# Pacing of the split weight loads on the sync queue during the first block's scans

A Trainium2 kernel in raw Bass, reviewed for correctness before it was run.

## The reference

~~~python
import math
import jax, jax.numpy as jnp
from jax import lax
import numpy as np
D_MODEL = 1024
BATCH = 1
SEQ = 512
DEPTH = 1
CTX_LEN = 256
GRID_W = 64
D_MIX = D_MODEL
D_CONV = D_MIX // 2
D_RWKV = D_MIX - D_CONV
RWKV_HEAD = 64
RWKV_HEADS = D_RWKV // RWKV_HEAD
W_LORA = 64
A_LORA = 64
G_LORA = 128
N_DIR = 2
D_FF = ((8 * D_MODEL // 3 + 127) // 128) * 128
PROJ = 3 * D_CONV + 3 * D_RWKV + W_LORA + A_LORA + G_LORA
RMS_EPS = 1e-6
GN_EPS = 64e-5
DECAY_SCALE = math.exp(-0.5)
def rms_norm(x, g):
    xf = x.astype(jnp.float32)
    y = xf * lax.rsqrt(jnp.mean(xf * xf, axis=-1, keepdims=True) + RMS_EPS)
    return (y * g.astype(jnp.float32)).astype(x.dtype)
def modulate(h, shift, scale):
    return h * (1 + scale) + shift
def split_proj(p):
    sizes = (D_CONV, D_CONV, D_CONV, D_RWKV, D_RWKV, D_RWKV, W_LORA, A_LORA, G_LORA)
    idx = [int(i) for i in np.cumsum(sizes)[:-1]]
    return jnp.split(p, idx, axis=-1)
def shortconv1d(u, w):
    up = jnp.pad(u, ((0, 0), (1, 1), (0, 0)))
    return up[:, :-2] * w[0] + up[:, 1:-1] * w[1] + up[:, 2:] * w[2]
def dwconv_grid(u, w, b, rows, cols):
    bsz, t, ch = u.shape
    img = u.reshape(bsz, rows, cols, ch)
    out = lax.conv_general_dilated(img, w[:, :, None, :].astype(u.dtype), (1, 1), "SAME",
                                   dimension_numbers=("NHWC", "HWIO", "NHWC"),
                                   feature_group_count=ch)
    return out.reshape(bsz, t, ch) + b
def to_heads(t):
    return t.astype(jnp.float32).reshape(t.shape[0], t.shape[1], RWKV_HEADS, RWKV_HEAD)
def wkv_scan(state0, r, decay, kk, b, v, k, reverse):
    def step(S, inp):
        r_t, w_t, kk_t, b_t, v_t, k_t = inp
        sa = jnp.einsum("bhvk,bhk->bhv", S, kk_t)
        S = (S * w_t[:, :, None, :] - sa[..., None] * b_t[:, :, None, :]
             + v_t[..., None] * k_t[:, :, None, :])
        return S, jnp.einsum("bhvk,bhk->bhv", S, r_t)
    xs = tuple(jnp.swapaxes(t, 0, 1) for t in (r, decay, kk, b, v, k))
    S, ys = lax.scan(step, state0, xs, reverse=reverse)
    return S, jnp.swapaxes(ys, 0, 1)
def rwkv_scans(r, k, v, w_lo, a_lo, lp, init):
    kk = to_heads(k * lp["k_k"])
    kk = kk * lax.rsqrt(jnp.maximum(jnp.sum(kk * kk, axis=-1, keepdims=True), 1e-24))
    rh, vh = to_heads(r), to_heads(v)
    y_sum = None
    finals = []
    for d in range(N_DIR):
        decay = jnp.exp(-DECAY_SCALE * jax.nn.sigmoid(lp["w0"][d] + jnp.tanh(w_lo) @ lp["w_up"][d]))
        a = jax.nn.sigmoid(lp["a0"][d] + a_lo @ lp["a_up"][d])
        k_d = k * (1 + (a - 1) * lp["k_a"])
        state, y = wkv_scan(init[d], rh, to_heads(decay), kk, kk * to_heads(a), vh, to_heads(k_d),
                            reverse=(d == 1))
        y_sum = y if y_sum is None else y_sum + y
        finals.append(state)
    return y_sum, finals
def rwkv_output(y, r, k, v, g_lo, lp):
    bsz, t = y.shape[:2]
    mu = jnp.mean(y, axis=-1, keepdims=True)
    var = jnp.mean(jnp.square(y - mu), axis=-1, keepdims=True)
    yn = ((y - mu) * lax.rsqrt(var + GN_EPS)).reshape(bsz, t, D_RWKV) * lp["ln_g"] + lp["ln_b"]
    bonus = jnp.sum(to_heads(r) * to_heads(k) * lp["r_k"].astype(jnp.float32), axis=-1, keepdims=True) * to_heads(v)
    gate = jax.nn.sigmoid(g_lo) @ lp["g_up"]
    return ((yn + bonus.reshape(bsz, t, D_RWKV)) * gate).astype(r.dtype)
def mixer_block(h, lp, init, need_output):
    cb, cc, cx, r, k, v, w_lo, a_lo, g_lo = split_proj(h @ lp["w_in"])
    y, finals = rwkv_scans(r, k, v, w_lo, a_lo, lp, init)
    if not need_output:
        return None, finals
    y_conv = cb * shortconv1d(cc * cx, lp["conv_a_w"])
    y_rwkv = rwkv_output(y, r, k, v, g_lo, lp)
    return jnp.concatenate([y_conv, y_rwkv], axis=-1) @ lp["w_out"], finals
def conv_ffn(h, lp, rows, cols):
    gate, val = jnp.split(h @ lp["ffn_w_up"], 2, axis=-1)
    gate = dwconv_grid(gate, lp["ffn_conv_w"], lp["ffn_conv_b"], rows, cols)
    return (jax.nn.silu(gate) * val) @ lp["ffn_w_down"]
def first_inputs(seed: int = 0) -> dict:
    key = jax.random.key(seed)
    ks = jax.random.split(key, 32)
    L, D = DEPTH, D_MODEL
    def nrm(k, shape, s):
        return jax.random.normal(k, shape, jnp.float32) * s
    return {
        "x": nrm(ks[0], (BATCH, SEQ, D), 1.0),
        "c": nrm(ks[1], (BATCH, D), 1.0),
        "ctx": nrm(ks[2], (BATCH, CTX_LEN, D), 1.0),
        "c_ctx": nrm(ks[3], (D,), 1.0),
        "ada_w": nrm(ks[4], (L, D, 6 * D), 0.5 * D ** -0.5),
        "ada_b": nrm(ks[5], (L, 6 * D), 0.01),
        "norm1_g": 1.0 + nrm(ks[6], (L, D), 0.1),
        "norm2_g": 1.0 + nrm(ks[7], (L, D), 0.1),
        "w_in": nrm(ks[8], (L, D, PROJ), D ** -0.5),
        "conv_a_w": nrm(ks[9], (L, 3, D_CONV), 3 ** -0.5),
        "rw_w0": nrm(ks[10], (L, N_DIR, D_RWKV), 0.5),
        "rw_w_up": nrm(ks[11], (L, N_DIR, W_LORA, D_RWKV), 0.5 * W_LORA ** -0.5),
        "rw_a0": nrm(ks[12], (L, N_DIR, D_RWKV), 0.5),
        "rw_a_up": nrm(ks[13], (L, N_DIR, A_LORA, D_RWKV), 0.5 * A_LORA ** -0.5),
        "rw_k_k": 0.85 + nrm(ks[14], (L, D_RWKV), 0.05),
        "rw_k_a": 1.0 + nrm(ks[15], (L, D_RWKV), 0.05),
        "rw_r_k": nrm(ks[16], (L, RWKV_HEADS, RWKV_HEAD), 0.1),
        "rw_g_up": nrm(ks[17], (L, G_LORA, D_RWKV), G_LORA ** -0.5),
        "rw_ln_g": 1.0 + nrm(ks[18], (L, D_RWKV), 0.1),
        "rw_ln_b": nrm(ks[19], (L, D_RWKV), 0.01),
        "w_out": nrm(ks[20], (L, D_MIX, D), D_MIX ** -0.5),
        "ffn_w_up": nrm(ks[21], (L, D, 2 * D_FF), D ** -0.5),
        "ffn_conv_w": nrm(ks[22], (L, 3, 3, D_FF), 1.0 / 3.0),
        "ffn_conv_b": nrm(ks[23], (L, D_FF), 0.01),
        "ffn_w_down": nrm(ks[24], (L, D_FF, D), D_FF ** -0.5),
        "final_g": 1.0 + nrm(ks[25], (D,), 0.1),
    }
def first_block(x, c, ctx, c_ctx, ada_w, ada_b, norm1_g, norm2_g, w_in, conv_a_w,
              rw_w0, rw_w_up, rw_a0, rw_a_up, rw_k_k, rw_k_a, rw_r_k, rw_g_up, rw_ln_g, rw_ln_b,
              w_out, ffn_w_up, ffn_conv_w, ffn_conv_b, ffn_w_down, final_g):
    bsz = x.shape[0]
    rows = x.shape[1] // GRID_W
    zero_state = jnp.zeros((bsz, RWKV_HEADS, RWKV_HEAD, RWKV_HEAD), jnp.float32)
    for l in range(DEPTH):
        last = l == DEPTH - 1
        lp = {
            "w_in": w_in[l], "conv_a_w": conv_a_w[l], "w0": rw_w0[l], "w_up": rw_w_up[l],
            "a0": rw_a0[l], "a_up": rw_a_up[l], "k_k": rw_k_k[l], "k_a": rw_k_a[l],
            "r_k": rw_r_k[l], "g_up": rw_g_up[l], "ln_g": rw_ln_g[l], "ln_b": rw_ln_b[l],
            "w_out": w_out[l], "ffn_w_up": ffn_w_up[l], "ffn_conv_w": ffn_conv_w[l],
            "ffn_conv_b": ffn_conv_b[l], "ffn_w_down": ffn_w_down[l],
        }
        mod = jax.nn.silu(c) @ ada_w[l] + ada_b[l]
        sh1, sc1, g1, sh2, sc2, g2 = [m[:, None, :] for m in jnp.split(mod, 6, axis=-1)]
        csh1, csc1, cg1, csh2, csc2, cg2 = jnp.split(jax.nn.silu(c_ctx) @ ada_w[l] + ada_b[l], 6, axis=-1)
        hc = modulate(rms_norm(ctx, norm1_g[l]), csh1, csc1)
        out_c, ctx_states = mixer_block(hc, lp, (zero_state, zero_state), not last)
        hx = modulate(rms_norm(x, norm1_g[l]), sh1, sc1)
        out_x, _ = mixer_block(hx, lp, ctx_states, True)
        x = x + g1 * out_x
        hx = modulate(rms_norm(x, norm2_g[l]), sh2, sc2)
        x = x + g2 * conv_ffn(hx, lp, rows, GRID_W)
        if not last:
            ctx = ctx + cg1 * out_c
            hc = modulate(rms_norm(ctx, norm2_g[l]), csh2, csc2)
            ctx = ctx + cg2 * conv_ffn(hc, lp, 1, ctx.shape[1])
    return rms_norm(x, final_g)
MIX_WIDTH = D_MODEL
HG_HEADS = 4
HG_DK = 128
HG_DV = 128
HG_KEY_WIDTH = HG_HEADS * HG_DK
HG_VAL_WIDTH = HG_HEADS * HG_DV
HG_CHUNK = 64
ATT_HEADS = 8
ATT_KV_HEADS = 2
ATT_GROUP = ATT_HEADS // ATT_KV_HEADS
ATT_HD = 64
ATT_Q_WIDTH = ATT_HEADS * ATT_HD
ATT_KV_WIDTH = ATT_KV_HEADS * ATT_HD
WINDOW = 128
ATT_BLOCK = 128
HG_COLS = 2 * HG_KEY_WIDTH + 2 * HG_VAL_WIDTH
ATT_COLS = ATT_Q_WIDTH + 2 * ATT_KV_WIDTH
IN_COLS = HG_COLS + ATT_COLS
D_FF_2 = 2816
CONV_W = 3
EPS = 1e-6
def rmsnorm(x, w, eps=EPS):
    xf = x.astype(jnp.float32)
    inv = lax.rsqrt(jnp.mean(xf * xf, axis=-1, keepdims=True) + eps)
    return (xf * inv * w.astype(jnp.float32)).astype(x.dtype)
def hgrn2_chunkwise(q, k, v, log_f):
    B, S, H, DK = q.shape
    DV = v.shape[-1]
    n = S // HG_CHUNK
    def to_chunks(a):
        return a.astype(jnp.float32).reshape(B, n, HG_CHUNK, H, a.shape[-1]).transpose(1, 0, 3, 2, 4)
    qc, kc, vc, gc = to_chunks(q), to_chunks(k), to_chunks(v), to_chunks(log_f)
    causal = jnp.tril(jnp.ones((HG_CHUNK, HG_CHUNK), dtype=bool))[:, :, None]
    def step(state, inp):
        qi, ki, vi, gi = inp
        b = jnp.cumsum(gi, axis=2)
        rel = b[:, :, :, None, :] - b[:, :, None, :, :]
        decay = jnp.exp(jnp.where(causal, rel, -jnp.inf))
        scores = jnp.einsum('bhtk,bhsk,bhtsk->bhts', qi, ki, decay)
        intra = jnp.einsum('bhts,bhsv->bhtv', scores, vi)
        inter = jnp.einsum('bhtk,bhkv->bhtv', qi * jnp.exp(b), state)
        b_last = b[:, :, -1:, :]
        new_state = state * jnp.exp(b_last)[:, :, 0, :, None] + jnp.einsum(
            'bhsk,bhsv->bhkv', ki * jnp.exp(b_last - b), vi)
        return new_state, intra + inter
    state0 = jnp.zeros((B, H, DK, DV), jnp.float32)
    _, out = lax.scan(step, state0, (qc, kc, vc, gc))
    return out.transpose(1, 0, 3, 2, 4).reshape(B, S, H, DV)
def sliding_window_attention_with_sinks(q, k, v, sinks):
    B, S = q.shape[0], q.shape[1]
    nb = S // ATT_BLOCK
    scale = 1.0 / math.sqrt(ATT_HD)
    qb = q.astype(jnp.float32).reshape(B, nb, ATT_BLOCK, ATT_KV_HEADS, ATT_GROUP, ATT_HD)
    def band_keys(a):
        ap = jnp.pad(a.astype(jnp.float32), ((0, 0), (ATT_BLOCK, 0), (0, 0), (0, 0)))
        ap = ap.reshape(B, nb + 1, ATT_BLOCK, ATT_KV_HEADS, ATT_HD)
        return jnp.concatenate([ap[:, :-1], ap[:, 1:]], axis=2)
    kb, vb = band_keys(k), band_keys(v)
    scores = jnp.einsum('bnqhgd,bnkhd->bnhgqk', qb, kb) * scale
    qi = jnp.arange(ATT_BLOCK)[:, None]
    kj = jnp.arange(2 * ATT_BLOCK)[None, :]
    dist = qi + ATT_BLOCK - kj
    band = (dist >= 0) & (dist < WINDOW)
    key_pos = jnp.arange(nb)[:, None] * ATT_BLOCK + jnp.arange(2 * ATT_BLOCK)[None, :] - ATT_BLOCK
    mask = band[None] & (key_pos >= 0)[:, None, :]
    scores = jnp.where(mask[None, :, None, None], scores, -jnp.inf)
    sink = sinks.astype(jnp.float32).reshape(ATT_KV_HEADS, ATT_GROUP)[None, None, :, :, None, None]
    m = jnp.maximum(jnp.max(scores, axis=-1, keepdims=True), sink)
    p = jnp.exp(scores - m)
    denom = jnp.sum(p, axis=-1, keepdims=True) + jnp.exp(sink - m)
    out = jnp.einsum('bnhgqk,bnkhd->bnqhgd', p / denom, vb)
    return out.reshape(B, S, ATT_HEADS * ATT_HD)
def causal_depthwise_conv(a, w, b):
    C = a.shape[-1]
    y = lax.conv_general_dilated(
        a, w[:, None, :].astype(a.dtype), window_strides=(1,), padding=[(CONV_W - 1, 0)],
        dimension_numbers=('NWC', 'WIO', 'NWC'), feature_group_count=C)
    return y + b.astype(a.dtype)
def second_inputs(seed: int = 0) -> dict:
    key = jax.random.key(seed)
    ks = jax.random.split(key, 16)
    f32 = jnp.float32
    nrm = lambda k, shape, s: jax.random.normal(k, shape, f32) * s
    return {
        "x": jax.random.normal(ks[0], (BATCH, SEQ, D_MODEL), f32),
        "norm_mix_w": 1.0 + nrm(ks[1], (DEPTH, D_MODEL), 0.02),
        "w_in": nrm(ks[2], (DEPTH, D_MODEL, IN_COLS), D_MODEL ** -0.5),
        "b_attn": nrm(ks[3], (DEPTH, ATT_COLS), 0.02),
        "lb_logits": nrm(ks[4], (DEPTH + 1, HG_KEY_WIDTH), 0.1),
        "hg_norm_w": 1.0 + nrm(ks[5], (DEPTH, HG_DV), 0.02),
        "sinks": nrm(ks[6], (DEPTH, ATT_HEADS), 0.5),
        "w_out": nrm(ks[7], (DEPTH, MIX_WIDTH, D_MODEL), MIX_WIDTH ** -0.5),
        "norm_ffn_w": 1.0 + nrm(ks[8], (DEPTH, D_MODEL), 0.02),
        "w_gate": nrm(ks[9], (DEPTH, D_MODEL, D_FF_2), D_MODEL ** -0.5),
        "w_up": nrm(ks[10], (DEPTH, D_MODEL, D_FF_2), D_MODEL ** -0.5),
        "conv_w": nrm(ks[11], (DEPTH, CONV_W, D_FF_2), CONV_W ** -0.5),
        "conv_b": nrm(ks[12], (DEPTH, D_FF_2), 0.02),
        "w_down": nrm(ks[13], (DEPTH, D_FF_2, D_MODEL), D_FF_2 ** -0.5),
        "final_norm_w": 1.0 + nrm(ks[14], (D_MODEL,), 0.02),
    }
def second_block(x, norm_mix_w, w_in, b_attn, lb_logits, hg_norm_w, sinks, w_out,
              norm_ffn_w, w_gate, w_up, conv_w, conv_b, w_down, final_norm_w):
    B, S, _ = x.shape
    lb_all = jnp.cumsum(jax.nn.softmax(lb_logits.astype(jnp.float32), axis=0), axis=0)[:DEPTH]
    h = x
    for l in range(DEPTH):
        u = rmsnorm(h, norm_mix_w[l])
        proj = u @ w_in[l]
        hq, hf, hi, hg, att = jnp.split(
            proj, [HG_KEY_WIDTH, 2 * HG_KEY_WIDTH, 2 * HG_KEY_WIDTH + HG_VAL_WIDTH, HG_COLS], axis=-1)
        lb = lb_all[l]
        f = lb + (1.0 - lb) * jax.nn.sigmoid(hf.astype(jnp.float32))
        log_f = jnp.log(f).reshape(B, S, HG_HEADS, HG_DK)
        k_hg = (1.0 - f).reshape(B, S, HG_HEADS, HG_DK)
        q_hg = hq.astype(jnp.float32).reshape(B, S, HG_HEADS, HG_DK) * (HG_DK ** -0.5)
        v_hg = hi.reshape(B, S, HG_HEADS, HG_DV)
        o_hg = hgrn2_chunkwise(q_hg, k_hg, v_hg, log_f)
        o_hg = rmsnorm(o_hg, hg_norm_w[l]).reshape(B, S, HG_VAL_WIDTH)
        o_hg = (o_hg * jax.nn.silu(hg.astype(jnp.float32))).astype(h.dtype)
        att = att + b_attn[l]
        aq, ak, av = jnp.split(att, [ATT_Q_WIDTH, ATT_Q_WIDTH + ATT_KV_WIDTH], axis=-1)
        o_att = sliding_window_attention_with_sinks(
            aq.reshape(B, S, ATT_HEADS, ATT_HD),
            ak.reshape(B, S, ATT_KV_HEADS, ATT_HD),
            av.reshape(B, S, ATT_KV_HEADS, ATT_HD),
            sinks[l]).astype(h.dtype)
        mix = jnp.concatenate([o_hg, o_att], axis=-1)
        h = h + mix @ w_out[l]
        v = rmsnorm(h, norm_ffn_w[l])
        gate = causal_depthwise_conv(v @ w_gate[l], conv_w[l], conv_b[l])
        h = h + (jax.nn.silu(gate) * (v @ w_up[l])) @ w_down[l]
    return rmsnorm(h, final_norm_w)
def setup_inputs(seed=0):
    out = dict(first_inputs(seed))
    for name, value in second_inputs(seed + 1).items():
        if name != "x":
            out[name + "_2"] = value
    return out
def reference(
    x, c, ctx, c_ctx, ada_w, ada_b, norm1_g, norm2_g, w_in, conv_a_w, rw_w0, rw_w_up, rw_a0,
    rw_a_up, rw_k_k, rw_k_a, rw_r_k, rw_g_up, rw_ln_g, rw_ln_b, w_out, ffn_w_up, ffn_conv_w,
    ffn_conv_b, ffn_w_down, final_g, norm_mix_w_2, w_in_2, b_attn_2, lb_logits_2, hg_norm_w_2,
    sinks_2, w_out_2, norm_ffn_w_2, w_gate_2, w_up_2, conv_w_2, conv_b_2, w_down_2,
    final_norm_w_2,
):
    x = first_block(
        x, c, ctx, c_ctx, ada_w, ada_b, norm1_g, norm2_g, w_in, conv_a_w, rw_w0, rw_w_up, rw_a0,
        rw_a_up, rw_k_k, rw_k_a, rw_r_k, rw_g_up, rw_ln_g, rw_ln_b, w_out, ffn_w_up, ffn_conv_w,
        ffn_conv_b, ffn_w_down, final_g,
    )
    return second_block(
        x, norm_mix_w_2, w_in_2, b_attn_2, lb_logits_2, hg_norm_w_2, sinks_2, w_out_2,
        norm_ffn_w_2, w_gate_2, w_up_2, conv_w_2, conv_b_2, w_down_2, final_norm_w_2,
    )
_drawn_inputs = setup_inputs
def setup_inputs(seed=0):
    import zlib
    import numpy as np
    out = dict(_drawn_inputs(seed))
    spreads = {}
    factors = {'ctx': 3.706,
     'c_ctx': 8.0,
     'rw_w_up': 3.573,
     'rw_k_k': 8.0,
     'rw_k_a': 5.677,
     'rw_ln_g': 3.886,
     'rw_ln_b': 8.0,
     'ffn_conv_b': 8.0,
     'b_attn_2': 3.978,
     'hg_norm_w_2': 5.973,
     'sinks_2': 8.0,
     'norm_ffn_w_2': 3.902,
     'conv_b_2': 5.795,
     'final_norm_w_2': 2.865}
    for name, (base, spread) in spreads.items():
        noise = np.random.default_rng([zlib.crc32(name.encode()), seed]).standard_normal(out[name].shape)
        drawn = base * np.exp(spread * noise) if base else spread * noise
        out[name] = __import__('jax').numpy.asarray(drawn.astype(out[name].dtype))
    for name, factor in factors.items():
        out[name] = (out[name] * factor).astype(out[name].dtype)
    return out
~~~

## The kernel before

This version passed the check below.

Parts that the change does not touch are left out, as marked.

~~~python
from contextlib import ExitStack
import numpy as np
import concourse.bass as bass
from concourse import mybir
F32 = mybir.dt.float32
F32R = mybir.dt.float32r
U32 = mybir.dt.uint32
ALU = mybir.AluOpType
ACT = mybir.ActivationFunctionType
AX = mybir.AxisListType
P = 128
D = 1024
KB = D // P
TX = 512
TC = 256
TT = TC + TX
DFF = 2816
FB = DFF // P
HALF = FB // 2
GRID_W = 64
GRID_H = TX // GRID_W
DECAY = float(np.exp(-0.5))
EPS = 1e-6
GN_EPS = 64e-5
HD = 64
L = 64
NJ = 4
NCC, NCX = TC // L, TX // L
NC = NCC + NCX
LEVELS = 6
HC = 128
NH = 4
NB = TX // HC
NQ = 8
HLEV = 7
LOW = 32
NHB = NH * NB
VEC = {}
# ... lines 39 to 45 left out
NVEC = _n
CON = {}
# ... lines 48 to 52 left out
NCON = _n
AT_LEVEL = CON["maskw"][0]
NFIRST = CON["maskw"][0]
NLEVEL = 6 * LOW
def constants():
# ... lines 58 to 92 left out
    c[:, NCON:] = np.tile(level.transpose(2, 0, 1).reshape(LOW, NLEVEL), (P // LOW, 1))
# ... lines 94 to 99 left out
RING = 2
STAGES = (("ADA1", 8, 1), ("W_IN", 8, 2), ("W_INB", 1, 3), ("W_INC", 4, 4), ("ADA2", 16, 1), ("W_OUT", 4, 2),
          ("UP1", FB, 2), ("DOWN1", 16, 1), ("W_IN2", 11, 2), ("W_OUT2", 4, 2), ("UP2", FB, 2), ("DOWN2", 16, 1))
SLOT, DONE = {}, []
# ... lines 104 to 110 left out
PARTS = 4
PACED = range(SLOT["ADA2"] + 2, SLOT["W_OUT"] + 2)
LANDED, _count = [], [0, 0]
for _g in range(_g):
    if _g >= SLOT["W_IN"]:
        _count[_g % 2] += PARTS if _g in PACED else 1
    LANDED.append(_count[_g % 2])
WHOLE = ("ADA1", "ADA2")
PIECE, FREED = {}, []
# ... lines 120 to 139 left out
def two_blocks(nc, xT, ctxT, vec, con, band, w8, w11, lora, gup, outT):
    with ExitStack() as ctx:
        def sb(name, shape, dt=F32):
            return ctx.enter_context(nc.sbuf_tensor(name, shape, dt))
        s = {}
        def sem(*names):
            for name in names:
                s[name] = ctx.enter_context(nc.semaphore(name))
        banks = [ctx.enter_context(nc.psum_tensor(f"bank{b}", [P, 512], F32)) for b in range(8)]
# ... lines 149 to 158 left out
        NARENA = 41792
        def overlay(name, at, dt, *shape):
            assert at + int(np.prod(shape)) <= NARENA
            with nc.sbuf_tensor(f"{name}_from", [P, at], F32) if at else ExitStack():
                with nc.sbuf_tensor(name, [P, *shape], dt) as a:
# ... lines 164 to 254 left out
        NSUM = 5
# ... lines 256 to 263 left out
        stat_wide = Area(0, x[:, :, :].rearrange("p k t -> p (k t)")).take(TT // P, 2 * NJ * HD)
        v_x = xa.take(NCX, 2, NJ, L)
        v_c = px[:, 4:8].rearrange("p c (e j t) -> p c e j t", e=2, j=NJ)
        stat = rstd_c[:, 8:8 + 2 * NJ * (TT // P)].rearrange("p (b h) -> p b h", h=2 * NJ)
        AS, AV = Area(at_scan), Area(4 * TT)
        class Scan:
            def __init__(self):
                self.S = AS.take(2, NJ, HD)
                self.w6 = AS.take(NJ, L)
                self.Y1 = AS.take(NJ, L)
                self.pe = AS.take(NJ, L + 1)
            def rest(self, d):
                A = AS if d else AV
                if d:
                    self.ktrt = A.take(3, NJ, 2 * L)
                self.at_nk = A.at
                self.nk = A.take(2, 2, NJ, 2 * L)
                if not d:
                    self.ktrt = A.take(3, NJ, 2 * L)
                self.cum = [rstd[:, NJ * L * d:NJ * L * d + NJ * L].rearrange("p (j t) -> p j t", j=NJ), AS.take(NJ, L)]
                self.bk = AS.take(NJ, 2, L)
                self.X, self.Y = (AS.take(NJ, L) for _ in range(2))
                self.gu = A.take(NJ, L)
                self.w = AS.take(NJ, 32)
                self.tok = AS.take(NJ, 2, L)
                self.plast = AS.take(4, NJ)
        scans = [Scan(), Scan()]
        assert AS.at <= at_up
        for d, sc in enumerate(scans):
            sc.rest(d)
        at_late = scans[1].at_nk + NJ * 4 * L
        up = [Area(at_late).take(4, P), scans[1].ktrt[:, 2]]
        rkr = Area(at_late + NJ * 4 * L).take(4, TX)
        state_pad = [gates[:, d, 1, 0:2] for d in range(2)]
        nk_third = [gates[:, d, 0, 0:NCC].rearrange("p n j t -> p (n j t)").rearrange(
            "p (e j t) -> p e j t", e=2, j=NJ) for d in range(2)]
        unka = AS.take(NJ)
        ada_row2 = AS.take(4, P)
        assert AV.at <= 9 * TT
        A3 = Area(staged + 6144)
        yst_wide, yc, ysq, y_free, y_free2, y_free3, y_rwkv = (A3.take(4, TX) for _ in range(7))
        yst_wide = yst_wide.rearrange("p b (j t) -> p b j t", j=NJ)
        yst = rstd_c[:, 8:8 + 8 * NJ].rearrange("p (b j h) -> p b j h", b=4, j=NJ)
        gate_gain = rT
        y_means = [banks[b] for b in (0, 3, 4, 7)]
        gate_banks = [banks[b] for b in (1, 5, 2, 6)]
        assert (staged, A3.at) == (at_n, at_s + 7 * 4 * TX)
        A4 = Area(0, ffn_sb)
        pad = [A4.take(GRID_H + 2, GRID_W + 2) for _ in range(2)]
        pad1 = [a.rearrange("p y x -> p (y x)")[:, 0:TX + 2] for a in pad]
        conv = [A4.take(TX) for _ in range(2)]
        silu = [A4.take(TX) for _ in range(2)]
        tap_w = [A4.take(10) for _ in range(2)]
        h_2 = Area(at_h).take(KB, TX)
        A5 = Area(0)
        qh, kh, vv, g2, aq = (A5.take(4, TX) for _ in range(5))
        ak, av = A5.take(TX), A5.take(TX)
        S_2, S_3 = A5.take(NH, HC), A5.take(NH, HC)
        assert A5.at == at_z
        Z = [A5.take(NHB * HC) for _ in range(2)]
        cum = A5.take(4, TX)
        sT, qe = A5.take(4, TX), A5.take(4, TX)
        assert A5.at == at_h
        S_in = [None, Area(at_w + 2 * KB * P).take(NH, HC), S_2, S_3]
        A6 = Area(at_mix)
        v_tok2, k_tok2 = A6.take(4, TX), A6.take(4, TX)
        diag = A6.take(NHB * LOW)
        band_sb = A6.take(2 * HC)
        vat = A6.take(NB, HC)
        lbv, oml = A6.take(4), A6.take(4)
        e_last, st2 = A6.take(NH, NB), A6.take(NHB)
        small = [[A6.take(4) for _ in range(5)] for _ in range(4)]
        hreset = diag
        og, sqg = vv, Area(at_z + NHB * HC).take(4, TX)
        pp = [Area(1024 * u).take(2, 2, 2 * HC) for u in range(4)]
        pT = [Area(at_z + 2 * NHB * HC + 1024 * u).take(2, 2, 2, HC) for u in range(2)]
        MIXED = (4, 5, 0, 1, 2, 3, 6, 7)
        MIX_HIGH = 5 * KB
        root_banks = [banks[b] for b in (3, 2, 0, 3)]
        def flat2(a):
            return a.rearrange("p h t -> p (h t)")
        def blocks16(a, t=HC):
            return a.rearrange("p (b t) -> p b t", t=t)
        def keys_of(i):
            return slice(0 if i else HC, 2 * HC)
        sem("x_in", "ctx_in", "vec_in", "con_in", "lora_in", *(f"ada_in{g}" for g in range(KB)), "slot_in0", "slot_in1")
        sem("product", "taken")
        sem("silu_c", "ada_row", "ada_turned", "mod", "squares", "square_sum", "mean_sq", "root", "root_mm", "sq_acc", "normed")
        sem("w_hi", "w_lo", "pair_half", "w_part", "h_f", "h_hi", "act_hi", "act_lo")
        sem("silu_pad", "head_sq", "head_sum", "head_rec", "head_root", "low_tanh", "conv_ready", "presets", "val_out",
            "z_mm", "gate", "pre_mm", "pre_out")
        sem("y_mean", "y_centred", "y_root_mm", "g_sig", "gate_mm", "gate_gain", "gate_bonus", "mixed")
        per_scan = ("cum", "pe", "einv", "kt", "rt", "bh", "kd", "kh", "nk_mm", "nk", "tok_mm", "tok", "Sp",
                    "gu_mm", "gu", "ds_mm", "S", "y_mm", "y_out", "nx_mm", "w", "dx_mm", "X", "Y1", "Y")
        for d in range(2):
            sem(*(f"{n}{d}" for n in per_scan))
        sem("pad_S")
        sem("pads_clean", "gate_in", "first_tap", "conv", "silu", "val_free")
        sem("masks_in", "lb", "forget", "cum_f", "cum_scan", "keys_hg", "g_silu", "pads2")
        sem("h_d", "h_e", "h_z", "h_mm", "h_s", "h_t", "h_ec", "h_qe", "h_v_mm", "h_v", "h_k_mm", "h_k", "h_ds", "h_S",
            "h_o_mm", "h_o", "h_r_mm", "h_n")
        sem("a_s_mm", "a_ds", "a_p", "a_es", "a_pn", "a_v_mm", "a_v", "a_t_mm", "a_t", "a_o_mm", "a_o")
        sem("mix2", "out")
        sem("dve_step", "act_step", "pool_step")
        class Steps:
            def __init__(self, eng, name):
                self.eng, self.sem, self.n, self.per, self.i = eng, s[name], 0, 0, 0
            def do(self, ins):
                ins.then_inc(self.sem, 1)
                self.n += 1
            def last(self, but=0):
                self.eng.wait_ge(self.sem, self.n - but + self.per * self.i)
            def loop(self, i, per):
                self.i, self.per, self.at = i, per, self.n
            def end(self, turns):
                assert self.n - self.at == self.per, (self.n - self.at, self.per)
                self.n = self.at + self.per * turns
                self.per = self.i = 0
        def slot_view(g, blocks=2 * KB):
            return ring[:, g % 2, 0:blocks * P].rearrange("p (k m) -> p k m", m=P)
        def slot_ready(eng, g, i):
            eng.wait_ge(s[f"slot_in{g % 2}"], 16 * LANDED[g] + 16 * i)
        PARTED = {"W_OUT": 0, "UP1": 1, "W_IN2": 2, "W_OUT2": 3}
        HALF_K = (slice(0, KB // 2), slice(KB // 2, KB))
        def place(d, n):
            if n < NCC:
                return n * L if d == 0 else TC - L - n * L
            return TC + (n - NCC) * L if d == 0 else TT - L - (n - NCC) * L
        def side(a, l, e):
            return a.rearrange("p (b e s) -> p b e s", e=2, s=1 << l - 1)[:, :, e, :]
        def sides(a, l, e):
            return a.rearrange("p j (b e s) -> p (j b) e s", e=2, s=1 << l - 1)[:, :, e, :]
        HALVES = (slice(0, HD), slice(HD, P))
        def head(r):
            return r.start // HD
        def across(r):
            return HALVES[1 - head(r)]
        def values(d, n):
            c = place(d, n) // L
            return v_c[:, c] if c < NCC else v_x[:, c - NCC]
        def keys_at(d, q):
            if q < NCC or q % 2:
                return scans[d].bk
            return kT[:, :, 2 * L * d:2 * L * d + 2 * L].rearrange("p j (e t) -> p j e t", e=2)
        def scores_at(d, q):
            if q < NCC:
                return scans[d].nk[:, q % 2]
            return scans[d].nk[:, (q + 2) % 3] if (q + 2) % 3 < 2 else nk_third[d]
        def keys_made(d, q):
            return gates[:, d, 0, place(d, q - 1) // L] if q else scans[0].tok[:, 2 * d:2 * d + 2].rearrange("p j e t -> p (j e) t")
        def value_bank(c):
            return banks[(6, 7, 2, 3)[(c + 1) % 4]]
        def met(n):
            return NCC - 1 - n if n < NCC else 2 * NCC + NCX - 1 - n
        bank = [banks[0:4], banks[4:8]]
        def four(b, at, w, of=None):
            return b[:, at:at + NJ * (of or w)].rearrange("p (j t) -> p j t", j=NJ)[:, :, 0:w]
        st, table_at = rstd_c[:, 0:8], rstd_c[:, 8:9]
        sums_a = [banks[4 + b][:, 0:1] for b in range(4)]
        sums_x = [banks[b][:, 0:1] for b in range(4)]
        sums_b = [banks[2][:, 0:1], banks[3][:, 0:1], banks[0][:, 0:1], banks[2][:, 1:2]]
        rr = rstd[:, :]
        FIRST = SLOT["W_IN"]
        TAKEN_IN = 35
        block = ctx.enter_context(nc.Block())
        @block.sync
        def _(sp):
            def load(g, i, src, at, used):
                if used is not None:
                    sp.wait_ge(s[used[0]], used[1])
                if src is w8:
                    to = ring[:, g % 2, :].rearrange("p (c n) -> p c n", c=2)
                    ap = w8[bass.ds(2 * at + 4 * i, 2)].rearrange("c p n -> p c n")
                else:
                    to = ring[:, g % 2, 0:HALF * P]
                    ap = w11[bass.ds(at + 2 * i, 1)].rearrange("c p n -> p (c n)")
                sp.dma_start(to, ap).then_inc(s[f"slot_in{g % 2}"], 16)
            def load_stage(name, src, at, begun=0):
                g = SLOT[name]
                _, n, per = next(st for st in STAGES if st[0] == name)
                for u in range(begun, min(2, n)):
                    load(g + u, 0, src, at + u, FREED[g + u - 2] if g > FIRST else None)
                if n > 3:
                    with sp.Fori(1, n // 2) as i:
                        for u in range(2):
                            by, n0 = FREED[g + u]
                            step = FREED[g + u + 2][1] - n0
                            load(g + u, i, src, at + u, (by, n0 - step + step * i))
                if n > 2 and n % 2:
                    load(g, n // 2, src, at, FREED[g + n - 3])
            def pace(m, u, e):
                if m < NCC - 2:
                    return m, 2 * (3 + 2 * u) + e
                return (m, 2 * 5 + e) if u == 0 else (m + 1, 2 * 2 + e)
            def load_paced(g, at, m, u):
                sp.wait_ge(s["product"], DONE[g - 2])
                to = ring[:, g % 2, :].rearrange("p (c n) -> p c n", c=2)
                for e in range(PARTS):
                    step, l = pace(m, u, e)
                    sp.wait_ge(s[("nx_mm0", "dx_mm0")[l % 2]], 5 * step + l // 2 - 1)
                    c, half = e // 2, slice(KB * P // 2 * (e % 2), KB * P // 2 * (e % 2 + 1))
                    sp.dma_start(to[:, c, half], w8[2 * at + c][:, half]).then_inc(s[f"slot_in{g % 2}"], 16)
            sp.dma_start(v[:, :], vec).then_inc(s["vec_in"], 16)
            def load_ada(first, last):
                for g in range(first, last):
                    sp.dma_start(ada_w[g].rearrange("p e k m -> p e (k m)"),
                                 w8[0:2 * KB].rearrange("(e k) p n -> p e k n", e=2)[:, :, g]).then_inc(s[f"ada_in{g}"], 16)
            sp.dma_start(k_[:, 0:NFIRST], con[:, 0:NFIRST]).then_inc(s["con_in"], 16)
            sp.dma_start(x[:, :, :], xT).then_inc(s["x_in"], 16)
            load_ada(0, 1)
            load(FIRST, 0, w8, 8, None)
            load_ada(1, KB)
            sp.dma_start(ctx_sb, ctxT).then_inc(s["ctx_in"], 16)
            load_stage("W_IN", w8, 8, 1)
            sp.dma_start(k_[:, NFIRST:NCON], con[:, NFIRST:NCON]).then_inc(s["masks_in"], 16)
            sp.wait_ge(s["product"], DONE[SLOT["W_IN"] - 1])
            for k, r in enumerate(HALVES):
                for d in range(2):
                    sp.dma_start(up[d][r].rearrange("p j t -> p (j t)"),
                                 lora[r].rearrange("p (d k n) -> p d k n", d=2, k=2)[:, d, k]).then_inc(s["lora_in"], 16)
            load_stage("W_INB", w8, 16)
            load_stage("W_INC", w8, 17)
            g = SLOT["ADA2"]
            for u in range(2):
                load(g + u, 0, w8, 21 + u, FREED[g + u - 2])
            for m in range(8):
                for u in range(2):
                    g = PACED[2 * m + u]
                    load_paced(g, 21 + g - SLOT["ADA2"], m, u)
            sp.wait_ge(s["bh0"], 2 * NCC)
            sp.dma_start(gup_sb, gup).then_inc(s["lora_in"], 16)
            load_stage("W_OUT", w8, 37, 2)
            load_stage("UP1", w8, 41)
            load_stage("DOWN1", w11, 0)
            for n, slot in enumerate((2, 3, 0, 1, 4, 5, 10, 8, 9, 6, 7)):
                g = SLOT["W_IN2"] + n
                load(g, 0, w8, 63 + slot, FREED[g - 2])
                if n == 3:
                    sp.dma_start(band_sb, band[:, 1, :]).then_inc(s["masks_in"], 16)
                    sp.dma_start(k_[:, AT_LEVEL:AT_LEVEL + NLEVEL], con[:, NCON:]).then_inc(s["masks_in"], 16)
            load_stage("W_OUT2", w8, 74)
            load_stage("UP2", w8, 78)
            load_stage("DOWN2", w11, 16)
            for k in range(0, KB, 2):
                sp.wait_ge(s["normed"], 8 * KB + k)
                sp.dma_start(outT[:, k:k + 2], x[:, k:k + 2, :]).then_inc(s["out"], 16)
            sp.wait_ge(s["out"], 16 * KB // 2)
        @block.tensor
        def _(pe):
            mm = nc.tensor.matmul
            def narrow(out, w, moving, **flags):
                for c in range(0, P, 32):
                    last = mm(out[c:c + 32], w[:, c:c + 32], moving, tile_position=(0, c), **flags)
                return last
            def ada_rows(w, out):
                for k in range(2):
                    for q in range(4):
                        last = mm(out[32 * q:32 * q + 32, :].rearrange("r (c m) -> r c m", c=2), siluc[:, 2 * q + k, :],
                                  w[:, :, 2 * q + k, :], start=k == 0, stop=k == 1, tile_position=(0, 32 * q))
                last.then_inc(s["product"], 1)
            def ada_sums(g):
                pe.wait_ge(s["ada_row"], g + 1)
                for e in range(2):
                    at = 2 * P * (g % 2) + P * e
                    last = narrow(banks[4 + g % 4][:, 2 * P + 2 * e:2 * P + 2 * e + 2], ada_row[:, g // 2, at:at + P], quarters,
                                  start=True, stop=True)
                last.then_inc(s["ada_turned"], 1)
            def sum_squares(sq, sums, count, first=0):
                for k in range(first, KB):
                    pe.wait_ge(s["squares"], count + k + 1)
                    last = blocks_summed(sums, sq[:, k, :], k == first, k == KB - 1 and not first)
                return last
            def blocks_summed(sums, src, first, last):
                for b, to in enumerate(sums):
                    ins = narrow(to, src[:, P * b:P * b + P], ones[:, 0:1], start=first, stop=last)
                return ins
            def sum_rest(acc, count):
                pe.wait_ge(s["sq_acc"], 1 + count)
                blocks_summed(sums_a, acc, True, False)
            def sum_last(sq, count):
                pe.wait_ge(s["squares"], count)
                blocks_summed(sums_a, sq, False, True).then_inc(s["square_sum"], 1)
            def root_spread(bank, at, blocks=4):
                for b in range(blocks):
                    last = nc.tensor.transpose(bank[:, P * b:P * b + P], st[:, at + b:at + b + 1].broadcast_to([P, P]), ident)
                last.then_inc(s["root_mm"], 1)
            def of_block(a, k):
                return a[k // 4][:, k % 4, :] if isinstance(a, list) else a[:, k, :]
            def split_product(out, w, n, hi, lo, k0, first, last, when=None, second=None):
                for k in range(n):
                    if when is not None:
                        pe.wait_ge(s[when[0]], when[1] + k + 1)
                    if second is not None and k == KB // 2:
                        pe.wait_ge(s["w_lo"], second)
                    for m, (a, b) in enumerate(((0, lo), (1, hi), (0, hi))):
                        ins = mm(out, w[:, a, k, :], of_block(b, k0 + k),
                                 start=first and k == 0 and m == 0, stop=last and k == n - 1 and m == 2)
                ins.then_inc(s["product"], 1)
            def paired_block(outs, ws, hi, lo, normed, k, parted=True):
                pe.wait_ge(s["normed"], normed + k + 1)
                for c, (out, w) in enumerate(zip(outs, ws)):
                    for m, (a, b) in enumerate(((0, lo), (1, hi), (0, hi))):
                        ins = mm(out, w[:, a, k, :], of_block(b, k), start=k == 0 and m == 0,
                                 stop=k == KB - 1 and m == 2)
                    if k == KB - 1:
                        ins.then_inc(s["product"], 1)
                    elif parted and c == 0 and k == KB // 2 - 1:
                        ins.then_inc(s["pair_half"], 1)
            def paired_product(outs, ws, hi, lo, normed):
                for k in range(KB):
                    paired_block(outs, ws, hi, lo, normed, k)
            def part_ready(name, n):
                pe.wait_ge(s["w_part"], 2 * PARTED[name] + 2)
                return n
            def stage(name, prods, taken, normed=None, before_last=None, base=0, begun=False, between=None, freed=None):
                n0 = PIECE[name]
                n = next(st[1] for st in STAGES if st[0] == name)
                q = len(prods)
                def body(i, u):
                    start = isinstance(i, int) and i == 0
                    if start and u == 0 and begun:
                        return
                    if start and u == 0 and normed is not None:
                        pe.wait_ge(s["w_lo"], n0 + 2)
                        if taken > 1:
                            pe.wait_ge(s["taken"], taken)
                        paired_product([banks[c][:, 0:t] for c, (_, _, t) in enumerate(prods)], w_of[name],
                                       *prods[0][1], normed)
                        return
                    for c, (blk, (hi, lo), t) in enumerate(prods):
                        second = None
                        if start and (u, c) == (1, 0) and name in PARTED:
                            second = part_ready(name, n0 + 3)
                        else:
                            pe.wait_ge(s["w_lo"], 4 * i + n0 + 2 * u + blk + 1)
                        if not start:
                            pe.wait_ge(s["taken"], 2 * q * i + taken + q * u + c + 1 - 2 * q)
                        elif freed and u == 0:
                            pe.wait_ge(s["taken"], min(freed + c, taken))
                        if between and start and (u, c) == (1, 1):
                            between()
                        if before_last and (i, u, c) == (1, 1, 3):
                            pe.wait_ge(s["head_rec"], 1)
                        split_product(banks[(base + q * u + c) % (2 * q)][:, 0:t], w_of[name][blk], KB, hi, lo, 0, True, True,
                                      second=second)
                if n == 1:
                    body(0, 0)
                elif before_last:
                    body(0, 0)
                    body(0, 1)
                    body(1, 0)
                    before_last()
                    body(1, 1)
                else:
                    in_pairs(pe, n, body, peel=True)
            def head_sums():
                pe.wait_ge(s["head_sq"], NJ)
                pe.wait_ge(s["taken"], 27)
                for j in range(NJ):
                    for b in range(TT // P):
                        last = narrow(banks[7][:, 8 * b + 2 * j:8 * b + 2 * j + 2], kk_sq[:, j, P * b:P * b + P], headpair,
                                      start=True, stop=True)
                last.then_inc(s["head_sum"], 1)
            def ffn_up(name, used, normed, beside=()):
                n0 = PIECE[name]
                def body(i, u):
                    if isinstance(i, int) and i == 0 and u == 0 and not beside:
                        pe.wait_ge(s["w_lo"], n0 + 2)
                        paired_product([banks[c][:, :] for c in range(2)], w_up, hf_hi, hf_lo, normed)
                        return
                    for c in range(2):
                        second = None
                        if isinstance(i, int) and (i, u, c) == (0, 1, 0) and name in PARTED:
                            second = part_ready(name, n0 + 3)
                        else:
                            pe.wait_ge(s["w_lo"], 4 * i + n0 + 2 * u + c + 1)
                        if not (isinstance(i, int) and i == 0):
                            pe.wait_ge(s[("gate_in", "val_free")[c]], 2 * i + used + u - 1)
                        first = isinstance(i, int) and i == 0 and u == 0 and c == 0
                        split_product(banks[2 * u + c][:, :], w_up[c], KB, hf_hi, hf_lo, 0, True, True,
                                      ("normed", normed) if first else None, second)
                        if isinstance(i, int) and i == 0 and u == 0 and beside:
                            beside[c]()
                in_pairs(pe, FB, body, peel=True)
            def ffn_down(name, taken, used):
                n0 = PIECE[name]
                def tile(i, m):
                    start = isinstance(i, int) and m == 0
                    if start:
                        pe.wait_ge(s["gate_in"], used + FB - 1)
                    else:
                        pe.wait_ge(s["taken"], taken + 2 * i + m - 1)
                    for half in range(2):
                        pe.wait_ge(s["w_lo"], 4 * i + n0 + 2 * m + half + 1)
                        split_product(banks[m][:, :], w_down[half], HALF, act_hi, act_lo, HALF * half,
                                      half == 0, half == 1, ("act_lo", used + HALF * half) if start else None)
                tile(0, 0)
                tile(0, 1)
                with pe.Fori(1, KB // 2) as i:
                    tile(i, 0)
                    tile(i, 1)
# ... lines 665 to 1209 left out
            def roots_spread(hd):
                if hd == 0:
                    pe.wait_ge(s["head_root"], 6)
                elif hd == 2:
                    pe.wait_ge(s["a_o"], 3)
                elif hd == 3:
                    pe.wait_ge(s["h_n"], 1)
                for n in range(NB):
# ... lines 1218 to 1221 left out
            def scores2(u):
                i, jj = u % NB, u // NB
                if u == 0:
                    pe.wait_ge(s["a_v"], 1)
                    pe.wait_ge(s["h_v"], NH)
                    pe.wait_ge(s["taken"], 51 + 16)
                elif u > 1:
                    pe.wait_ge(s["a_t"], 2 * u - 2)
                if u == NB:
# ... lines 1231 to 1262 left out
            def out2_begun(first, last):
                for n in range(first, last):
# ... lines 1265 to 1271 left out
                    for c in range(2):
# ... lines 1273 to 1275 left out
                        if n == KB - 1:
                            ins.then_inc(s["product"], 1)
                        elif c == 0 and n == 5:
                            ins.then_inc(s["pair_half"], 1)
            for t in range(2, 9):
# ... lines 1281 to 1363 left out
        def _(se):
# ... lines 1365 to 1408 left out
            def squares_split(name, taken, to, gain=None, then=None):
                part_high(name)
                for j in range(4):
                    for c in range(2):
                        m = 2 * j + c
                        if m == 0:
                            rest_high(name)
                        elif j < 3:
                            split_up(name, (j + 1) // 2, (j + 1) % 2, c)
                        elif then:
                            high(w_up[c], SLOT[then], KB, c * KB, DONE[SLOT[name] - 1], 0, 0)
                        se.wait_ge(s["taken"], taken + m + 1)
# ... lines 1421 to 1691 left out
            def ffn(first, up, down, taken, name):
# ... lines 1693 to 1710 left out
                def body(i, u, last=False):
# ... lines 1712 to 1719 left out
                    if start and u == 0:
                        if name == 1:
                            rest_high(up)
                    elif not last and not ahead:
                        split_up(up, i + u, 1 - u, 0)
                    if name == 1:
# ... lines 1726 to 1772 left out
            def taken2(t):
                if t == 0:
                    rest_high("W_IN2")
                elif t < 20:
                    high(w_in2[t % 2], SLOT["W_IN2"] + t // 2 + 1, KB, t % 2 * KB, p_in2 + t + 1, 0, 0)
                bank, bias = banks[t % 2][:, :], vcol("batt")
                se.wait_ge(s["product"], p_in2 + t + 1)
                if t < 4:
                    ins = act_f(cum[:, t, :], bank, ACT.Sigmoid)
                elif t < 8:
                    ins = act_f(qh[:, t - 4, :], bank, ACT.Copy, scale=HC ** -0.5)
                elif t < 12:
                    ins = act_f(vv[:, t - 8, :], bank, ACT.Copy)
                elif t < 14:
                    ins = act_f((ak, av)[t - 12], bank, ACT.Identity, bias=bias[:, t - 8:t - 7])
                elif t < 18:
                    ins = act_f(aq[:, t - 14, :], bank, ACT.Identity, bias=bias[:, t - 14:t - 13])
                else:
# ... lines 1791 to 2082 left out
        def _(dve):
            V = nc.vector
# ... lines 2085 to 2545 left out
            def residual(name, gate=None, low=None, then=None, base=0):
# ... lines 2547 to 2552 left out
                for j in range(4):
                    for c in range(2):
                        m = 2 * j + c
                        if m == 0:
                            part_low(name)
                            rest_low(name)
                        elif j < 3:
                            low_up(name, (j + 1) // 2, (j + 1) % 2, c)
                        elif then:
                            low_up(then, 0, 0, c)
                        residual_tile(p0 + m + 1, 0, m, banks[(base + m) % 4], gate)
# ... lines 2564 to 2577 left out
            def ffn(first, up, down, taps, per, gate=None, scale=None):
                p0 = DONE[SLOT[up] - 1]
                def body(i, u, last=False):
# ... lines 2581 to 2583 left out
                    if start and u == 0:
                        if up in PARTED:
                            part_low(up)
                            rest_low(up)
                    elif not last:
                        if not ahead:
                            low_up(up, i + u, 1 - u, 0)
# ... lines 2591 to 2928 left out
def kernel(**inputs):
# ... lines 2930 to 2933 left out
    args = {n: nc.dram_tensor(n, a.shape, mybir.dt.from_np(a.dtype), kind="ExternalInput").ap()
            for n, a in arrays.items()}
    out = nc.dram_tensor("outT", (P, KB, TX), F32, kind="ExternalOutput").ap()
# ... lines 2937 to 2941 left out
~~~

## The change

Sixteen ring slots, the rest of ADA2 and the first two of W_OUT, are loaded in four quarter transfers each, spread over the steps of the forward scan. The change also paces these quarters by their own landings, so that the sync queue keeps about two of them outstanding. Before the third and fourth quarter it waits on the slot's own landing semaphore. Before the first and second it waits on the previous slot's semaphore, with thresholds taken from `LANDED`.

~~~diff
--- before.py
+++ after.py
@@ -460,8 +460,12 @@
                 to = ring[:, g % 2, :].rearrange("p (c n) -> p c n", c=2)
                 for e in range(PARTS):
                     step, l = pace(m, u, e)
                     sp.wait_ge(s[("nx_mm0", "dx_mm0")[l % 2]], 5 * step + l // 2 - 1)
+                    if e > 1:
+                        sp.wait_ge(s[f"slot_in{g % 2}"], 16 * (LANDED[g] - PARTS + e - 1))
+                    elif g > PACED[0]:
+                        sp.wait_ge(s[f"slot_in{(g - 1) % 2}"], 16 * (LANDED[g - 1] - 1 + e))
                     c, half = e // 2, slice(KB * P // 2 * (e % 2), KB * P // 2 * (e % 2 + 1))
                     sp.dma_start(to[:, c, half], w8[2 * at + c][:, half]).then_inc(s[f"slot_in{g % 2}"], 16)
             sp.dma_start(v[:, :], vec).then_inc(s["vec_in"], 16)
             def load_ada(first, last):
~~~

## The check

The check is the build for the chip, then a run in the instruction-level simulator with its race detector on. The run must end, and the outputs must be finite and agree with the reference within bounds. The ways it can end:

A. it passes
B. a data race: two accesses to the same memory (SBUF, PSUM or DRAM) that nothing orders, a PSUM bank conflict among them
C. a semaphore race: a wait that different increments can meet, or an increment or clear that is not ordered with a wait and can change what the wait sees
D. deadlock or hang: instructions wait on each other for ever, whether the build finds the cycle, the simulator stops, or the run times out
E. NaN or inf turns up in an output or on the way
F. wrong values: finite, but they differ from the reference by more than the check allows
G. a read of memory that was never written or still holds another tile's data, or an access out of bounds
H. the build refuses the kernel: no space, an operand or instruction that the hardware rules do not allow, or a check of the builder such as low-precision accumulation
I. the chip stops the program with an error

## The review, before the run

Only `load_paced` on the sync engine changes. No data movement, address or consumer wait is altered. The questions are whether the new waits can be met, and whether each has one meaning.

**Counts.** The first paced slot is g = 23, since ADA2 starts at 21. Slots 9, 11, 13, 15, 17, 19 and 21 each add one transfer to `slot_in1`, so its count is 7 before g = 23 and `LANDED[23]` = 11.
- For e = 2 the wait is 16·(11−4+1) = 128, and for e = 3 it is 144.
- For g = 24, e = 0 waits `slot_in1` ≥ 160 and e = 1 waits ≥ 176.
- Every threshold is covered by transfers that sync has already issued, and `g > PACED[0]` skips the case with no paced predecessor.

**Deadlock.** Issued transfers land without help from another engine, so each new wait ends. The waits on `product`, `nx_mm0` and `dx_mm0` are unchanged. Sync only becomes later. Safe.

**Ring reuse.** `sp.wait_ge(s["product"], DONE[g - 2])` still precedes the first quarter, so the slot's previous reader is done. The quarters write disjoint `to[:, c, half]` regions. Safe.

**Consumers.** `slot_ready` waits for 16·`LANDED[g]`, the whole slot. The next transfer on that parity is issued only after the slot's readers are done. That wait has one possible set of increments, both before and after the change.

**The new partial waits.** These deserve the least trust. All four quarters of a slot increment the same semaphore: `.then_inc(s[f"slot_in{g % 2}"], 16)`.

At g = 23 the value is settled at 112 when quarters 0 and 1 are issued. Nothing makes quarter 1 wait for quarter 0 to land. The pace waits concern PE scan products, and PE has not waited on this slot yet. For later slots the new e = 1 wait is on the other parity's semaphore.

Sync then waits for 128 with 32 increments outstanding from two unordered transfers. Quarter 0 can meet it, quarter 1 can, or a mixture of their sixteen completions can. The Trainium skill's page "DMA: Bandwidth & Descriptors" says that completion is not FIFO per issuing engine. It also says that two transfers in flight on one semaphore can fill each other's count, and asks for one semaphore per in-flight slot.

The same fault recurs at e = 3: threshold 144 with quarters 0, 1 and 2 not individually known to have landed. It recurs at e = 0 of the next slot: threshold 160 of 176, with all four quarters issued. Only the e = 1 wait, for the full count, is unambiguous.

The damage to data is nil, because no read depends on the partial wait. A detector that asks which increment satisfied a wait still has no single answer. Scan steps may in practice separate the quarters in time, but that gives no ordering edge.

The surrounding code avoids this pattern. `ada_in{g}` is one semaphore per transfer for eight overlapping loads. The final `out` wait is for the whole 16·KB/2. The earlier quarters were only ever waited for as a complete slot.

**Other classes.** Shapes, dtypes, PSUM use, memory initialisation and numerics are untouched. The build sees only ordinary waits with constant thresholds.

The main route to a pass is a checker that treats transfers of one queue as completing in order, or that judges only by the simulated times.

Chances: A 0.18, B 0.03, C 0.74, D 0.03, E 0.00, F 0.01, G 0.00, H 0.01, I 0.00.

Forecast: C

## The result

The version failed with a semaphore race.

~~~text
SemaphoreRace: SP (I-127) waits for semaphore $114 slot_in1 >= 128, which can be met by SP (I-122) (incremented it to 128) and also by SP (I-124) (incremented it to 144): on hardware the wait may pass after either.
~~~

## The repair

A later version passed the same check. Against the failing version:

~~~diff
--- before.py
+++ after.py
@@ -445,34 +445,30 @@
                     load(g + u, 0, src, at + u, FREED[g + u - 2] if g > FIRST else None)
                 if n > 3:
                     with sp.Fori(1, n // 2) as i:
                         for u in range(2):
                             by, n0 = FREED[g + u]
                             step = FREED[g + u + 2][1] - n0
                             load(g + u, i, src, at + u, (by, n0 - step + step * i))
                 if n > 2 and n % 2:
                     load(g, n // 2, src, at, FREED[g + n - 3])
-            def pace(m, u, e):
-                if m < NCC - 2:
-                    return m, 2 * (3 + 2 * u) + e
-                return (m, 2 * 5 + e) if u == 0 else (m + 1, 2 * 2 + e)
-            def load_paced(g, at, m, u):
-                sp.wait_ge(s["product"], DONE[g - 2])
-                to = ring[:, g % 2, :].rearrange("p (c n) -> p c n", c=2)
+            def load_paced(m):
                 for e in range(PARTS):
-                    step, l = pace(m, u, e)
-                    sp.wait_ge(s[("nx_mm0", "dx_mm0")[l % 2]], 5 * step + l // 2 - 1)
-                    if e > 1:
-                        sp.wait_ge(s[f"slot_in{g % 2}"], 16 * (LANDED[g] - PARTS + e - 1))
-                    elif g > PACED[0]:
-                        sp.wait_ge(s[f"slot_in{(g - 1) % 2}"], 16 * (LANDED[g - 1] - 1 + e))
                     c, half = e // 2, slice(KB * P // 2 * (e % 2), KB * P // 2 * (e % 2 + 1))
-                    sp.dma_start(to[:, c, half], w8[2 * at + c][:, half]).then_inc(s[f"slot_in{g % 2}"], 16)
+                    for u in range(2):
+                        g = PACED[2 * m + u]
+                        at = 21 + g - SLOT["ADA2"]
+                        to = ring[:, g % 2, :].rearrange("p (c n) -> p c n", c=2)
+                        if e == 0:
+                            sp.wait_ge(s["product"], DONE[g - 2])
+                        else:
+                            sp.wait_ge(s[f"slot_in{g % 2}"], 16 * (LANDED[g] - PARTS + e))
+                        sp.dma_start(to[:, c, half], w8[2 * at + c][:, half]).then_inc(s[f"slot_in{g % 2}"], 16)
             sp.dma_start(v[:, :], vec).then_inc(s["vec_in"], 16)
             def load_ada(first, last):
                 for g in range(first, last):
                     sp.dma_start(ada_w[g].rearrange("p e k m -> p e (k m)"),
                                  w8[0:2 * KB].rearrange("(e k) p n -> p e k n", e=2)[:, :, g]).then_inc(s[f"ada_in{g}"], 16)
             sp.dma_start(k_[:, 0:NFIRST], con[:, 0:NFIRST]).then_inc(s["con_in"], 16)
             sp.dma_start(x[:, :, :], xT).then_inc(s["x_in"], 16)
             load_ada(0, 1)
             load(FIRST, 0, w8, 8, None)
@@ -485,21 +481,19 @@
                 for d in range(2):
                     sp.dma_start(up[d][r].rearrange("p j t -> p (j t)"),
                                  lora[r].rearrange("p (d k n) -> p d k n", d=2, k=2)[:, d, k]).then_inc(s["lora_in"], 16)
             load_stage("W_INB", w8, 16)
             load_stage("W_INC", w8, 17)
             g = SLOT["ADA2"]
             for u in range(2):
                 load(g + u, 0, w8, 21 + u, FREED[g + u - 2])
             for m in range(8):
-                for u in range(2):
-                    g = PACED[2 * m + u]
-                    load_paced(g, 21 + g - SLOT["ADA2"], m, u)
+                load_paced(m)
             sp.wait_ge(s["bh0"], 2 * NCC)
             sp.dma_start(gup_sb, gup).then_inc(s["lora_in"], 16)
             load_stage("W_OUT", w8, 37, 2)
             load_stage("UP1", w8, 41)
             load_stage("DOWN1", w11, 0)
             for n, slot in enumerate((2, 3, 0, 1, 4, 5, 10, 8, 9, 6, 7)):
                 g = SLOT["W_IN2"] + n
                 load(g, 0, w8, 63 + slot, FREED[g - 2])
                 if n == 3:
~~~

## Why

**The fault.** Two lines make it together. Every quarter of a slot increments one semaphore: `.then_inc(s[f"slot_in{g % 2}"], 16)`. The new line `sp.wait_ge(s[f"slot_in{g % 2}"], 16 * (LANDED[g] - PARTS + e - 1))` then waits for a value part-way through the quarters already issued.

**The arithmetic.** `PACED` starts at ADA2's slot plus 2, which is g = 23. Odd slots 9 to 21 contribute seven whole transfers, so `slot_in1` stands at 112 when g = 23 begins. That value is settled: `sp.wait_ge(s["product"], DONE[g - 2])` follows the reader of slot 21, which had waited for the whole slot. Four quarters bring `LANDED[23]` to 11.

At g = 23 quarters 0 and 1 go out with no wait on a landing, because `g > PACED[0]` is false. Sync then reaches e = 2 and waits for 16·(11−4+2−1) = 128. One of the two outstanding quarters is enough to reach 128, and both together reach 144.

**The message.** It names the wait `slot_in1 >= 128`, one increment to 128 (I-122) and one to 144 (I-124). No other wait on `slot_in1` in the printed code comes to 128. I-122 and I-124 are therefore taken to be quarters 0 and 1 of g = 23; this is inferred from the values. The scan waits on `nx_mm0` and `dx_mm0` do not help, since they follow PE's work and not the landing of a quarter.

By the same count the e = 3 wait (144, three quarters issued) and the next slot's e = 0 wait (160, four issued) are open too. The message reports one wait, so no run shows those two.

**The repair.** The line that removes the fault is `sp.wait_ge(s[f"slot_in{g % 2}"], 16 * (LANDED[g] - PARTS + e))` for every e above 0. Without the `- 1`, and applied from e = 1, it waits for all quarters issued so far to that slot. At g = 23 the values are 128, 144 and 160, with one, two and three quarters issued. Each semaphore then has at most one of these quarters in flight, and only that one can meet the wait. At e = 0 the `product` wait leaves the semaphore settled. The waits on the previous slot's semaphore, a partial count at e = 0 and the full count at e = 1, are gone as well.

This is a cure, not a silencing: the order of the quarters on a semaphore is now real.

Taking `u` inside the loop over `e`, with the changed signature and the call `load_paced(m)`, lets two slots of different parity alternate, so about two transfers stay outstanding. That serves throughput and is not needed for the race. Dropping `pace` and the scan waits has nothing to do with the race either.

A smaller repair would keep the old loops, wait at each e above 0 for `16 * (LANDED[g] - PARTS + e)`, and drop the previous-slot branch. It would leave at most one quarter of a slot outstanding, though a slot's last quarter could still overlap the next slot's first ones, which are on the other semaphore. Not run.

## On a chip

The partial wait is ambiguous on hardware too: the skill page "DMA: Bandwidth & Descriptors" says completions are not FIFO per issuing engine and that two transfers on one semaphore can fill each other's count. By the printed code the harm would be limited to the pacing, since `slot_ready` waits for `16 * LANDED[g]`, the whole slot, and no data is read on the strength of the partial wait. No chip run is shown.

## The review in hindsight

The review was right, down to the wait. The step that decided it was counting `slot_in1` to 112 before g = 23 and then asking how many increments were outstanding when sync waits for 128: "Quarter 0 can meet it, quarter 1 can, or a mixture". The tool's 128 and 144 fit those two quarters.

Noticing that nothing makes quarter 1 wait for quarter 0 to land, and that the scan waits do not either, ruled out an order between the two quarters. Separating harm to data from ambiguity of the wait was also sound: it kept the forecast away from a data race or wrong values. The two further places it names, e = 3 and the next slot's e = 0, follow by the same count but are not confirmed by the message.

## What to carry to other kernels

When a wait is added on a semaphore shared by several transfers, write down the settled value, the increments issued since then, and the threshold. If the threshold is above the settled value but less than the total issued by several unordered transfers, more than one completion can meet the wait, even when all transfers come from one queue. If a wait has to come between transfers on one semaphore, wait for the full count issued so far on it before issuing the next transfer on it, and get overlap by alternating between different semaphores. Waits on another engine's progress do not order transfers whose landing no wait or drain of that engine shows, directly or through another engine.
